# A change to a kernel

A Trainium2 kernel in raw Bass. Each change is traced through the code before it is run; then its result is given, and at the end why.

## The inputs

From the reference program:

~~~python
D_MODEL = 1024
BATCH = 1
SEQ = 512
DEPTH = 1
DEC_BATCH = 8
DEC_SEQ = 8
PAST_LEN = 4096
PAGE_SIZE = 128
D_MIX = D_MODEL
D_A = D_MIX // 2
D_B = D_MIX - D_A
GROUP_DIM = 64
N_GROUPS_A = D_A // GROUP_DIM
N_GROUPS_B = D_B // GROUP_DIM
CONV_A = 3
CONV_B = 31
IN_COLS = 3 * D_A + 2 * D_B
N_EXPERT_GROUPS = 4
EXPERTS_PER_GROUP = 8
N_EXPERTS = N_EXPERT_GROUPS * EXPERTS_PER_GROUP
TOP_K_FINE = 2
D_EXPERT = D_MODEL // 4
RMS_EPS = 1e-6
LN_EPS = 1e-5
kernel_name = "hymba_conv_hier_moe_step"
_drawn_inputs = setup_inputs
def setup_inputs(seed: int = 0) -> dict:
    key = jax.random.key(seed)
    ks = jax.random.split(key, 24)
    f32 = jnp.float32
    nrm = lambda k, shape, s: jax.random.normal(k, shape, f32) * s
    return {
        "x_prompt": nrm(ks[0], (BATCH, SEQ, D_MODEL), 1.0),
        "x_sample": nrm(ks[1], (DEC_BATCH, DEC_SEQ, D_MODEL), 1.0),
        "state_conv_a": nrm(ks[2], (DEPTH, DEC_BATCH, CONV_A - 1, D_A), 1.0),
        "state_conv_b": nrm(ks[3], (DEPTH, DEC_BATCH, CONV_B - 1, D_B), 1.0),
        "g_mix": 1.0 + nrm(ks[4], (DEPTH, D_MODEL), 0.02),
        "w_in": nrm(ks[5], (DEPTH, D_MODEL, IN_COLS), D_MODEL ** -0.5),
        "conv_a_w": nrm(ks[6], (DEPTH, CONV_A, D_A), CONV_A ** -0.5),
        "conv_b_w": nrm(ks[7], (DEPTH, CONV_B, D_B), CONV_B ** -0.5),
        "conv_b_bias": nrm(ks[8], (DEPTH, D_B), 0.02),
        "ln_g": 1.0 + nrm(ks[9], (DEPTH, D_B), 0.02),
        "ln_b": nrm(ks[10], (DEPTH, D_B), 0.02),
        "w_out": nrm(ks[11], (DEPTH, D_MIX, D_MODEL), D_MIX ** -0.5),
        "g_ffn": 1.0 + nrm(ks[12], (DEPTH, D_MODEL), 0.02),
        "w_coarse": nrm(ks[13], (DEPTH, D_MODEL, N_EXPERT_GROUPS), D_MODEL ** -0.5),
        "b_coarse": nrm(ks[14], (DEPTH, N_EXPERT_GROUPS), 0.01),
        "w_fine": nrm(ks[15], (DEPTH, N_EXPERT_GROUPS, D_MODEL, EXPERTS_PER_GROUP), D_MODEL ** -0.5),
        "b_fine": nrm(ks[16], (DEPTH, N_EXPERT_GROUPS, EXPERTS_PER_GROUP), 0.01),
        "w_gate": nrm(ks[17], (DEPTH, N_EXPERTS, D_MODEL, D_EXPERT), D_MODEL ** -0.5),
        "w_up": nrm(ks[18], (DEPTH, N_EXPERTS, D_MODEL, D_EXPERT), D_MODEL ** -0.5),
        "w_down": nrm(ks[19], (DEPTH, N_EXPERTS, D_EXPERT, D_MODEL), D_EXPERT ** -0.5),
        "g_final": 1.0 + nrm(ks[20], (D_MODEL,), 0.02),
    }
def setup_inputs(seed=0):
    import zlib
    import numpy as np
    out = dict(_drawn_inputs(seed))
    spreads = {}
    factors = {'conv_b_bias': 3.144,
     'ln_g': 8.981,
     'ln_b': 3.759,
     'b_coarse': 11.549,
     'b_fine': 13.663,
     'g_final': 25.722,
     'g_ffn': 3.09}
    for name, (base, spread) in spreads.items():
        noise = np.random.default_rng([zlib.crc32(name.encode()), seed]).standard_normal(out[name].shape)
        drawn = base * np.exp(spread * noise) if base else spread * noise
        out[name] = __import__('jax').numpy.asarray(drawn.astype(out[name].dtype))
    for name, factor in factors.items():
        out[name] = (out[name] * factor).astype(out[name].dtype)
    return out
~~~

## The kernel

This version passes the check below. Parts that the changes do not touch are left out, as marked.

~~~python
import concourse.bass as bass
from concourse import mybir
from contextlib import ExitStack
D = 1024
P = 128
KC = D // P
SEQ = 512
NS, SL = 8, 8
NTOK = SEQ + NS * SL
NT = (NTOK + P - 1) // P
TROWS = [min(P, NTOK - t * P) for t in range(NT)]
CUT = [slice(0, 2 * P), slice(2 * P, NTOK)]
LEN = [2 * P, NTOK - 2 * P]
DA = 512
CC = DA // P
KA, KB = 3, 31
HA, HB = KA - 1, KB - 1
UA = HA + SEQ + NS * (HA + SL)
UB = HB + SEQ + NS * (HB + SL)
SA, SB = HA + SEQ, HB + SEQ
WA, WB = HA + SL, HB + SL
NG, EG = 4, 8
NE = NG * EG
F = 256
T = 64
NSLOT = 6
WR = 2 * NG + NE
NEVER = -3.0e38
NPAIR = NE // 2
NBLK = NPAIR + NE + (2 * NTOK - NE * (T // 2 + 1)) // T
NIDX = NBLK + 4
PAD = 2048
QR = NS * HB // 2
XN_DVE = 4
RMS_EPS, LN_EPS = 1e-6, 1e-5
def build_step(nc, a, out):
    fp32, bf16, fp16 = mybir.dt.float32, mybir.dt.bfloat16, mybir.dt.float16
    i32, u32 = mybir.dt.int32, mybir.dt.uint32
    ALU = mybir.AluOpType
    ACT = mybir.ActivationFunctionType
    AX = mybir.AxisListType
    y_prompt, y_sample, na_p, nb_p, na_s, nb_s = out
    ctx = ExitStack()
    with ctx:
        def sb(name, shape, dt=fp32):
            return ctx.enter_context(nc.sbuf_tensor(name, shape, dt))
        def sem(name):
            return ctx.enter_context(nc.semaphore(name))
        h2_dram = nc.dram_tensor("h2_rows", (NTOK, D), fp32, kind="Internal").ap()
        y_dram = nc.dram_tensor("y_rows", (2 * NTOK, D), fp32, kind="Internal").ap()
        y_half = y_dram.rearrange("r (h d) -> (r h) d", h=2)
        PART = KC * F
        RX = sb("region_x", [P, NT * D])
        RH = sb("region_h", [P, NT * D])
        RW = sb("region_w", [P, 5 * KC * DA])
# ... lines 56 to 60 left out
        hT = RH[:, 0:KC * NTOK].rearrange("p (k n) -> p k n", k=KC)
        x1 = RH[:, :].rearrange("p (t d) -> p t d", t=NT)
        SEC = KC * DA
        sec = {n: RW[:, i * SEC:(i + 1) * SEC].rearrange("p (k n) -> p k n", k=KC)
               for i, n in enumerate(["vb", "gb", "c", "va", "b"])}
        w_out_sb = RW[:, 0:2 * SEC].rearrange("p (k n) -> p k n", k=KC)
        places = [(SLOT0, 0, SLOT0, 2 * PART),
# ... lines 68 to 86 left out
        gffn = ub_t[:, 0:D]
        gfin = ub_t[:, 0:D]
        stage = [RX[0:T, 0:D], RX[T:P, 0:D]]
        xT = z_t[:, 2 * PART:2 * PART + KC * T].rearrange("p (k n) -> p k n", k=KC)
        yblk = [ua_t[:, 3 * P + b * D // 2:3 * P + (b + 1) * D // 2] for b in range(2)]
        sg_m = ua_t[:, 0:P]
        hid = ua_t[:, P:2 * P]
        hidT = ua_t[:, 2 * P:3 * P]
        yg = [[(SLOT0 if k == 0 else RW)[:, t * D:(t + 1) * D] for t in range(NT)] for k in range(2)]
        ident = sb("ident", [P, P])
        lnmean = sb("lnmean", [P, P])
        before = sb("before", [P, P], bf16)
        onesb = sb("onesb", [P, P], bf16)
        pst = sb("pst", [P, DA])
        prow = pst[0:KB + KA + 3, :]
        grow = sb("grow", [2 * KC, P])
        par = sb("par", [P, CC * (KB + KA + 3)])
        gains = sb("gains", [P, 2 * KC])
        gmix, gffn_k = gains[:, 0:KC], gains[:, KC:2 * KC]
        sa_rows = sb("sa_rows", [NS * HA, DA])
        sb_rows = sb("sb_rows", [P, 2 * DA])
        st_b = sb_rows
        xrow = sb_rows[0:T, :]
        st_p = pst
        hist_b = sb("hist_b", [P, CC * NS * HB])[:, :].rearrange("p (c n) -> p c n", c=CC)
        hist_a = sb("hist_a", [P, CC * NS * HA])[:, :].rearrange("p (c n) -> p c n", c=CC)
        wr = sb("wr", [P, KC * WR])
        rbias = sb("rbias", [P, WR])
        small = sb("small", [P, 64])
        lg = sb("lg", [P, NT * WR])
        RTW = 900
        rt = sb("rt", [P, RTW])
        rti = sb("rti", [P, 160], i32)
        rtu = sb("rtu", [P, 32 + 8 * NT], u32)
        maskb = sb("maskb", [P, NT * NE], bf16)
        gidx = sb("gidx", [T, NIDX], u32)
        sidx = sb("sidx", [P, NIDX], u32)
        gcol = sb("gcol", [T, 2], u32)
        scol = sb("scol", [P, 2], u32)
        bound = sb("bound", [1, NE + 4], i32)
        PAIRS, ODD, LASTP = NE + 1, NE + 2, NE + 3
        eps_rms, eps_ln = small[:, 60:61], small[:, 61:62]
        carry = sb("carry", [P, 4])[:, :]
        NCON = 22 + 2 * CC
        NP = KB + KA + 3
        parv = par[:, :].rearrange("p (c n) -> p c n", c=CC)
        def wB(c, j):
            return parv[:, c, j:j + 1]
        def wA(c, j):
            return parv[:, c, KB + j:KB + j + 1]
        ps = [ctx.enter_context(nc.psum_tensor(f"bank{i}", [P, 512], fp32)) for i in range(8)]
# ... lines 138 to 150 left out
        s_sq1 = sem("s_sq1")
        s_rms1, s_rms2, s_rms3, s_lnsd = sem("s_rms1"), sem("s_rms2"), sem("s_rms3"), sem("s_lnsd")
        s_xn = sem("s_xn")
        s_xT = sem("s_xT")
# ... lines 155 to 200 left out
        s_gi = sem("s_gi")
        s_si = sem("s_si")
        s_stage = sem("s_stage")
        s_gath = [sem(f"s_gath{b}") for b in range(2)]
        s_xt_ps = sem("s_xt_ps")
        s_xt = sem("s_xt")
        s_gu = sem("s_gu")
        s_silu = sem("s_silu")
        s_hid = sem("s_hid")
        s_hT_ps = sem("s_hT_ps")
        s_hidT = sem("s_hidT")
        s_down = sem("s_down")
        s_yc = sem("s_yc")
        s_ysc = [sem(f"s_ysc{b}") for b in range(2)]
        s_mv = sem("s_mv")
        s_wexp = [[sem(f"s_wexp{i}_{n}") for n in ("gate", "up", "down")] for i in range(NSLOT)]
        s_yg = [[sem(f"s_yg{k}_{t}") for t in range(NT)] for k in range(2)]
        s_sq3 = sem("s_sq3")
        s_fin1, s_fin = sem("s_fin1"), sem("s_fin")
        s_rstd3, s_scaled = sem("s_rstd3"), sem("s_scaled")
        s_norm = [sem(f"s_norm{t}") for t in range(NT)]
        s_out = sem("s_out")
        at = [0]
        def col(n):
            at[0] += n
            return rt[:, at[0] - n:at[0]]
        iota32, iotaq, rplace = col(NE), col(NBLK), col(P)
        iota16, groupof = col(NPAIR), col(NE)
        row_f = col(2 * NT)
        halfp = col(1)
        pgr, ngm, w12 = col(NT), col(NT), col(2 * NT)
        sbase = col(NE)
        pfx = [col(16 + NE), col(16 + NE)]
        pick2 = col(4 * NE)
        v8 = col(8 * NT)
        e4, barred, masked, dlt = col(NG * NT), col(NE), col(NE), col(NT)
        mark = col(2)
        low32, sgn, sgnq, lower = col(2 * NT), col(2 * NT), col(2 * NT), col(2 * NT)
# ... lines 239 to 242 left out
        def coli(n):
            ati[0] += n
            return rti[:, ati[0] - n:ati[0]]
# ... lines 246 to 254 left out
        def two(v, t):
            return v[:, 2 * t:2 * t + 2]
        def ranks(t):
            bank = 6 + min(t, NT - 1) % 2
            return ps[bank][:, 64 + t * NE:64 + (t + 1) * NE]
        def place_rows(engine, t):
            for i in (2 * t, 2 * t + 1):
                ins = engine.tensor_scalar(ohr[:, i, :], rplace, rplf[:, i:i + 1], row_f[:, i:i + 1],
                                           ALU.is_equal, ALU.mult)
            return ins
        lgv = lg[:, :].rearrange("p (t n) -> p t n", t=NT)
        wrv = wr[:, :].rearrange("p (k n) -> p k n", k=KC)
        def sample(ap, start, width, lo, n):
            return ap[:, start:start + NS * width].rearrange("p (s w) -> p s w", s=NS)[:, :, lo:lo + n]
        block = ctx.enter_context(nc.Block())
        @block.sync
        def _(sp):
            xp, xs = a["x_prompt"][0], a["x_sample"].rearrange("s l d -> (s l) d")
            def rows_of(t):
                return xp[t * P:(t + 1) * P, :] if t < NT - 1 else xs[:, :]
            def load_x(t):
                sp.dma_start(x_in[0:TROWS[t], t, :], rows_of(t)).then_inc(s_x[t], 16)
            cols = {"b": 0, "c": 1, "va": 2, "vb": 3, "gb": 4}
            w_in = a["w_in"][0].rearrange("(k p) n -> p k n", p=P)
            def load_vb(lo, hi, done):
                sp.dma_start(sec["vb"][:, lo:hi, :], w_in[:, lo:hi, cols["vb"] * DA:(cols["vb"] + 1) * DA]).then_inc(done, 16)
            for t in range(2):
                load_x(t)
# ... lines 283 to 302 left out
            def load_part(i, part, e):
                dst = slot_dn[i] if part == 2 else slot_gu[i][:, part * PART:(part + 1) * PART]
                sp.dma_start(dst, parts[part][:, bass.ds(e, 1), :].rearrange("p e n -> p (e n)"))\
                  .then_inc(s_wexp[i][part], 16)
            def load_expert(i, e):
                for part in range(3):
                    load_part(i, part, e)
# ... lines 310 to 321 left out
            for t in range(NT):
                sp.dma_start(x1[0:TROWS[t], t, :], rows_of(t)).then_inc(s_xr, 16)
            sp.wait_ge(s_cb, 1)
            load_part(0, 2, 0)
# ... lines 326 to 343 left out
            def reload(it, i):
                last = sp.value_load(bound[0:1, bass.ds(it * NSLOT + (i + 1 - NSLOT), 1)],
                                     min_val=1, max_val=NBLK)
                for part in range(3):
                    if part == 0:
                        sp.wait_ge(s_gu, last)
                    if part == 2:
                        sp.wait_ge(s_down, last)
                    load_part(i, part, it * NSLOT + i)
# ... lines 353 to 358 left out
            odd = sp.value_load(bound[0:1, ODD:ODD + 1], min_val=0, max_val=1)
            sp.wait_ge(s_ysc[1], pairs * 16)
            sp.wait_ge(s_ysc[0], (pairs + odd) * 16)
            for t in range(NT):
                for k in range(2):
                    sp.dma_start(yg[k][t][0:TROWS[t], :], y_dram[k * NTOK + t * P:k * NTOK + t * P + TROWS[t], :])\
                      .then_inc(s_yg[k][t], 16)
            for t in range(NT):
                dst = y_prompt[0, t * P:(t + 1) * P, :] if t < NT - 1 else y_sample.rearrange("s l d -> (s l) d")
                sp.wait_ge(s_norm[t], 1)
                sp.dma_start(dst, x1[0:TROWS[t], t, :]).then_inc(s_out, 16)
            sp.wait_ge(s_hout, 16 * 5)
            sp.wait_ge(s_out, 16 * NT)
        @block.scalar
        def _(act):
            def rms(at, n, t, squared, done):
                act.wait_ge(squared, t + 1)
                nc.scalar.activation(small[0:n, at + 24 + t:at + 25 + t], small[0:n, at + t:at + t + 1], ACT.Sqrt,
                                     scale=1.0 / D, bias=eps_rms[0:n, :]).then_inc(done, 1)
            for i, name in enumerate(("g_mix", "g_ffn")):
                act.dma_start(grow[i * KC:(i + 1) * KC, :], a[name][0].rearrange("(k p) -> k p", p=P)).then_inc(s_gmix, 16)
# ... lines 380 to 382 left out
            for t in range(NT):
# ... lines 384 to 387 left out
                nc.scalar.activation(sqj[0:n, :], x_in[0:n, t, :], ACT.Square,
                                     accum_out=small[0:n, t:t + 1]).then_inc(s_sq1, 1)
                rms(0, n, t, s_sq1, s_rms1)
            for t in range(XN_DVE, NT):
# ... lines 392 to 396 left out
            def evac(i, bank, dst, func):
                act.wait_ge(s_chunk, i + 1)
                for j in range(2):
                    ins = nc.scalar.activation(dst[:, CUT[j]], ps[2 * bank + j][:, 0:LEN[j]], func)
                ins.then_inc(s_evac, 1)
# ... lines 402 to 419 left out
            for c in range(CC):
# ... lines 421 to 424 left out
                if c == 1:
                    act.wait_ge(s_hist, 3)
                    nc.scalar.activation(st_p[0:HB, :], ps[6][0:HB, :], ACT.Copy)
                    nc.scalar.activation(st_b[0:QR, 0:DA], ps[7][0:QR, :], ACT.Copy).then_inc(s_histc, 1)
                if c == 3:
                    act.wait_ge(s_var, 1)
                    for j in range(2):
                        nc.scalar.activation(rs[:, CUT[j]], ps[6 + j][:, 0:LEN[j]], ACT.Sqrt, bias=eps_ln).then_inc(s_lnsd, 1)
                if c:
                    act.wait_ge(s_za, c)
                evac(2 * CC + 3 * c + 2, 2, st[4], ACT.Copy)
                if c == 1:
                    act.wait_ge(s_hist, 4)
                    nc.scalar.activation(st_b[0:QR, DA:2 * DA], ps[6][0:QR, :], ACT.Copy).then_inc(s_histc, 1)
                if c == 2:
                    for k in range(CC):
                        act.wait_ge(s_dev, k + 1)
                        nc.scalar.activation(sq[:, k, :], z[:, CC + k, :], ACT.Square).then_inc(s_sqb, 1)
            for j in range(2):
                for k in range(CC):
                    act.wait_ge(s_zn, j * CC + k + 1)
                    nc.scalar.activation(z[:, CC + k, CUT[j]], z[:, CC + k, CUT[j]], ACT.Silu,
                                         scale=parv[:, k, KB + KA + 1:KB + KA + 2],
                                         bias=parv[:, k, KB + KA + 2:KB + KA + 3]).then_inc(s_zb, 1)
            act.wait_ge(s_var, 1)
            act.dma_start(gffn, a["g_ffn"].to_broadcast([P, D])).then_inc(s_gf, 16)
            for t in range(NT):
                n = TROWS[t]
                act.wait_ge(s_x1, 2 * t + 2)
                if t >= 2:
                    act.wait_ge(s_h2d[t % 2], 16 * (t // 2))
                nc.scalar.activation(h2[0:n, t % 2, :], x1[0:n, t, :], ACT.Square,
                                     accum_out=small[0:n, 8 + t:9 + t]).then_inc(s_sq2, 1)
                rms(8, n, t, s_sq2, s_rms2)
                if t:
                    act.wait_ge(s_lg, t)
                for j in range(2):
                    act.wait_ge(s_x1t, 2 * t + j + 1)
                    nc.scalar.activation(x1T[:, 4 * j:4 * j + 4, 0:n],
                                         ps[4 + j][:, 0:4 * n].rearrange("p (k n) -> p k n", k=4), ACT.Copy)\
                      .then_inc(s_x1T, 1)
                act.wait_ge(s_h2, t + 1)
                act.dma_start(h2_dram[t * P:t * P + n, :], h2[0:n, t % 2, :]).then_inc(s_h2d[t % 2], 16)
            act.wait_ge(s_histc, 4)
            act.dma_start(gfin, a["g_final"].rearrange("(l d) -> l d", l=1).to_broadcast([P, D])).then_inc(s_gfin, 16)
            act.dma_start(nb_p[0, 0], st_p[0:HB, :]).then_inc(s_hout, 16)
            act.dma_start(na_s[0].rearrange("s j c -> (s j) c"), st_p[32:32 + NS * HA, :]).then_inc(s_hout, 16)
# ... lines 472 to 478 left out
            act.wait_ge(s_tab, 1)
            pairs = act.value_load(bound[0:1, PAIRS:PAIRS + 1], min_val=NPAIR // 2, max_val=NBLK // 2)
            odd = act.value_load(bound[0:1, ODD:ODD + 1], min_val=0, max_val=1)
            def tokens_out(n):
                act.wait_ge(s_xt_ps, n)
                nc.scalar.activation(xT[:, :, :].rearrange("p k n -> p (k n)"), ps[0][:, :], ACT.Copy).then_inc(s_xt, 1)
            def block_of(q, b):
                act.wait_ge(s_gu, q * 2 + (b + 1))
                nc.scalar.activation(sg_m, ps[1][:, 0:P], ACT.Silu).then_inc(s_silu, 1)
                tokens_out(q * 2 + (b + 2))
                act.wait_ge(s_down, q * 2 + (b + 1))
                if not isinstance(q, int):
                    act.wait_ge(s_ysc[b], q * 16)
                nc.scalar.activation(yblk[b], ps[3][:, :], ACT.Copy).then_inc(s_yc, 1)
            tokens_out(1)
            for b in range(2):
                block_of(0, b)
            with act.Fori(1, pairs) as q:
                for b in range(2):
                    block_of(q, b)
            with act.If(odd > 0):
                block_of(pairs, 0)
            nc.scalar.activation(small[:, 62:63], eps_rms, ACT.Sqrt)
            for t in range(NT):
                n = TROWS[t]
                act.wait_ge(s_fin, t + 1)
                nc.scalar.activation(yg[0][t][0:n, :], x1[0:n, t, :], ACT.Square,
                                     accum_out=small[0:n, 16 + t:17 + t]).then_inc(s_sq3, 1)
                rms(16, n, t, s_sq3, s_rms3)
                if t < NT - 1:
                    act.wait_ge(s_rstd3, t + 1)
                    nc.scalar.activation(x1[0:n, t, :], x1[0:n, t, :], ACT.Copy,
                                         scale=small[0:n, 40 + t:41 + t]).then_inc(s_scaled, 1)
        @block.gpsimd
        def _(pool):
            pool.memset(eps_rms, RMS_EPS).then_inc(s_eps, 1)
            pool.memset(ident[:, :], 0.0).then_inc(s_const0, 1)
            pool.memset(before[:, :], 1.0).then_inc(s_const0, 1)
            pool.memset(lnmean[:, :], 1.0 / DA).then_inc(s_const, 1)
            pool.memset(onesb[:, :], 1.0).then_inc(s_const, 1)
            for c in range(CC):
                pool.memset(ub[:, c, 0:HB], 0.0).then_inc(s_const, 1)
                pool.memset(ua[:, c, 0:HA], 0.0).then_inc(s_const, 1)
            pool.memset(lg[:, :], 0.0).then_inc(s_const, 1)
            pool.memset(rbias[:, NG:2 * NG], NEVER).then_inc(s_const, 1)
            pool.memset(wrv[:, :, NG:2 * NG], 0.0).then_inc(s_const, 1)
            pool.memset(carry, 0.0).then_inc(s_const, 1)
            pool.memset(nbi[:, 0:16], 0).then_inc(s_const, 1)
            for v in pfx:
                pool.memset(v[:, 0:16], 0.0).then_inc(s_const, 1)
            pool.memset(bound[0:1, 0:1], 0).then_inc(s_const, 1)
            pool.memset(gidx[:, NBLK:NIDX], PAD).then_inc(s_const, 1)
            pool.memset(eps_ln, LN_EPS).then_inc(s_const, 1)
            H = T // 4
            halves = rplace.rearrange("p (k h a b) -> p k h a b", k=2, h=2, a=H)
            rows_lower, rows_upper = halves[:, :, 0, :, :], halves[:, :, 1, :, :]
            for v, pat, base, mul in ((iota32, [[1, NE]], 0, 0), (iotaq, [[1, NBLK]], 1, 0),
# ... lines 536 to 540 left out
                pool.iota(v, pattern=pat, base=base, channel_multiplier=mul,
                          allow_small_or_imprecise_dtypes=True).then_inc(s_const, 1)
            pool.wait_ge(s_const0, 2)
            pool.affine_select(out=ident[:, :], in_=ident[:, :], compare_op=ALU.not_equal, fill=1.0,
                               base=0, pattern=[[-1, P]], channel_multiplier=1).then_inc(s_const, 1)
            pool.affine_select(out=before[:, :], in_=before[:, :], compare_op=ALU.is_gt, fill=0.0,
# ... lines 547 to 562 left out
            for c in range(CC):
# ... lines 564 to 572 left out
                if c:
                    pool.wait_ge(s_za, c)
                pool.tensor_scalar(tA[:, 0:n3], ua[:, c, 0:n3], wA(c, 0), None, ALU.mult).then_inc(s_pa, 1)
                pool.tensor_scalar(tB[:, 0:n3], ua[:, c, 1:1 + n3], wA(c, 1), None, ALU.mult).then_inc(s_pa, 1)
                pool.wait_ge(s_pa, base + 2)
                pool.tensor_tensor(tA[:, 0:n3], tA[:, 0:n3], tB[:, 0:n3], ALU.add).then_inc(s_pa, 1)
                pool.wait_ge(s_pa, base + 3)
                pool.tensor_scalar(tB[:, 0:n3], ua[:, c, 2:2 + n3], wA(c, 2), None, ALU.mult).then_inc(s_pa, 1)
                pool.wait_ge(s_pa, base + 4)
                pool.tensor_tensor(tA[:, 0:n3], tA[:, 0:n3], tB[:, 0:n3], ALU.add).then_inc(s_pa, 1)
# ... lines 583 to 592 left out
            pool.memset(RX[:, 0:D], 0.0).then_inc(s_stage, 1)
            pool.wait_ge(s_tab, 1)
            pool.wait_ge(s_stage, 1)
            for i in range(2):
                pool.wait_ge(s_h2d[i], 16 * ((NT + 1 - i) // 2))
            def fetch(b, rows):
                pool.indirect_dma_start(stage[b], None, h2_dram[:, :],
                                        bass.IndirectOffsetOnAxis(ap=rows, axis=0),
                                        bounds_check=NTOK - 1, oob_is_err=False).then_inc(s_gath[b], 16)
            for b in range(2):
                fetch(b, gidx[:, b:b + 1])
            pairs = pool.value_load(bound[0:1, PAIRS:PAIRS + 1], min_val=NPAIR // 2, max_val=NBLK // 2)
            odd = pool.value_load(bound[0:1, ODD:ODD + 1], min_val=0, max_val=1)
            def gather(g, b):
                pool.tensor_copy(gcol[:, b:b + 1], gidx[:, bass.ds(g, 1)]).then_inc(s_gi, 1)
                pool.wait_ge(s_gi, g - 1)
                pool.tensor_tensor(carry[:, 0:1], carry[:, 1:2], carry[:, 1:2], ALU.add)
                fetch(b, gcol[:, b:b + 1])
            def scatter(g, b):
                pool.wait_ge(s_yc, g + 2)
                pool.tensor_copy(scol[:, b:b + 1], sidx[:, bass.ds(g, 1)]).then_inc(s_si, 1)
                pool.wait_ge(s_si, g + 1)
                pool.tensor_tensor(carry[:, 2:3], carry[:, 1:2], carry[:, 1:2], ALU.add)
                pool.indirect_dma_start(y_half, bass.IndirectOffsetOnAxis(ap=scol[:, b:b + 1], axis=0),
                                        yblk[b], None,
                                        bounds_check=4 * NTOK - 1, oob_is_err=False).then_inc(s_ysc[b], 16)
            for g in range(2, 4):
                pool.wait_ge(s_mv, g - 1)
                gather(g, g % 2)
            with pool.Fori(0, pairs) as h:
                for b in range(2):
                    pool.wait_ge(s_mv, h * 2 + (b + 3))
                    gather(h * 2 + (b + 4), b)
                    scatter(h * 2 + b, b)
            with pool.If(odd > 0):
                scatter(pairs * 2, 0)
            for t in range(NT - 1):
                pool.wait_ge(s_scaled, t + 1)
                pool.tensor_tensor(x1[:, t, :], x1[:, t, :], gfin, ALU.mult).then_inc(s_norm[t], 1)
        @block.vector
        def _(dve):
            done = [0]
            def link(ins):
                done[0] += 1
                ins.then_inc(s_dve, 1)
                dve.wait_ge(s_dve, done[0])
            dve.wait_ge(s_const, NCON)
            nc.vector.tensor_copy(row_f, rowi)
            link(nc.vector.tensor_scalar(nblki, parti, T.bit_length() - 1, None, ALU.arith_shift_right))
            link(nc.vector.tensor_copy(halfp, nblki))
            def rstd(at, n, t):
                c = small[0:n, at + 24 + t:at + 25 + t]
                link(nc.vector.reciprocal(c, c))
            def gain_in(t):
                n = TROWS[t]
                dve.wait_ge(s_xT, t + 1)
                for j in range(2):
                    ins = nc.vector.tensor_tensor(hT[:, 4 * j:4 * j + 4, t * P:t * P + n],
                                                  ps[4 + 2 * (t % 2) + j][:, 0:4 * n].rearrange("p (k n) -> p k n", k=4),
                                                  gmix[:, 4 * j:4 * j + 4].unsqueeze(2).to_broadcast([P, 4, n]), ALU.mult)
                ins.then_inc(s_hT, 1)
            def norm_in(t):
                n = TROWS[t]
                dve.wait_ge(s_rms1, t + 1)
                if t >= XN_DVE:
                    c = small[0:n, 24 + t:25 + t]
                    nc.vector.reciprocal(c, c).then_inc(s_rstd1, 1)
                    return
                rstd(0, n, t)
                if t >= 2:
                    dve.wait_ge(s_xT, t - 1)
                nc.vector.tensor_scalar(xn[0:n, t % 2, :], x_in[0:n, t, :], small[0:n, 24 + t:25 + t], None,
                                        ALU.mult).then_inc(s_xn, 1)
            norm_in(0)
# ... lines 667 to 679 left out
            def conv(ins):
                done_conv[0] += 1
                ins.then_inc(s_conv, 1)
                return done_conv[0]
# ... lines 684 to 713 left out
            def add_chunks(v, ready):
                for k in (0, 2):
                    ready(k + 2)
                    ins = nc.vector.tensor_tensor(sq[:, k, :], v(k), v(k + 1), ALU.add)
                link(ins)
                return nc.vector.tensor_tensor(sq[:, 0, :], sq[:, 0, :], sq[:, 2, :], ALU.add)
            add_chunks(lambda k: z[:, CC + k, :], lambda k: None).then_inc(s_cb, 1)
            dve.wait_ge(s_mu, 1)
            for k in range(CC):
# ... lines 723 to 735 left out
            def logits(t):
                n = TROWS[t]
                dve.wait_ge(s_lg, t + 1)
                nc.vector.scalar_tensor_tensor(out=lgv[0:n, t, :], in0=ps[6 + t % 2][0:n, 0:WR], scalar=small[0:n, 32 + t:33 + t],
                                               in1=rbias[0:n, :], op0=ALU.mult, op1=ALU.add).then_inc(s_lgc, 1)
# ... lines 741 to 764 left out
            def some(v, t, k):
                return v[:, 2 * t:2 * (t + k)]
            def rank_sum(t, at=0):
                return nc.vector.tensor_tensor(pick2[:, at * 2 * NE:(at + 1) * 2 * NE].rearrange("p (k e) -> p k e", k=2),
                                               ohe[:, 2 * t:2 * t + 2, :],
                                               ranks(t).unsqueeze(1).to_broadcast([P, 2, NE]), ALU.mult)
            def rank_of(t, k=1):
                return nc.vector.tensor_reduce(some(rankf, t, k),
                                               pick2[:, 0:2 * k * NE].rearrange("p (k e) -> p k e", e=NE), AX.X, ALU.add)
            def split(t, k=1):
                nc.vector.tensor_scalar(some(qrel, t, k), some(ranki, t, k), T.bit_length() - 1, None, ALU.arith_shift_right)
                return nc.vector.tensor_scalar(some(rpl, t, k), some(ranki, t, k), T - 1, None, ALU.bitwise_and)
            def shifted(t, k=1):
                return nc.vector.tensor_scalar(some(ranki, t, k), some(rankf, t, k), float(T // 2), None, ALU.add)
            def halve(t, k=1):
                nc.vector.tensor_tensor(some(sgnq, t, k), some(qrel, t, k), some(sgn, t, k), ALU.mult)
                return nc.vector.scalar_tensor_tensor(out=some(lower, t, k), in0=some(qrel, t, k), scalar=0.0,
                                                      in1=some(low32, t, k), op0=ALU.is_equal, op1=ALU.mult)
            def placed(t, k=1):
                return nc.vector.tensor_tensor(some(rplf, t, k), some(rpl, t, k), some(lower, t, k), ALU.subtract)
            def place(t):
                dve.wait_ge(s_rank, t + 1)
                rank_sum(t).then_inc(s_ranked, 1)
                dve.wait_ge(s_ranked, t + 1)
                link(rank_of(t))
                link(shifted(t))
                link(split(t))
                link(halve(t))
                placed(t).then_inc(s_place, 1)
# ... lines 794 to 849 left out
            for t in (NT - 2, NT - 1):
                place_rows(nc.vector, t).then_inc(s_placel, 1)
            nc.vector.tensor_scalar(bound[0:1, PAIRS:PAIRS + 1], nblki[0:1, :], 1, None, ALU.arith_shift_right)
            nc.vector.tensor_scalar(bound[0:1, ODD:ODD + 1], nblki[0:1, :], 1, None, ALU.bitwise_and)
            link(nc.vector.tensor_scalar(pairi[0:1, :], nblki[0:1, :], 1, None, ALU.arith_shift_right))
            nc.vector.tensor_scalar(bound[0:1, LASTP:LASTP + 1], pairi[0:1, :], -1, None, ALU.add)
            dve.wait_ge(s_inv, 1)
            nc.vector.tensor_scalar(vge[0:T, :], ps[0][0:T, 0:NBLK], float(PAD - NTOK), -float(NTOK), ALU.is_le, ALU.mult)
            link(nc.vector.tensor_scalar(vrow, ps[0][:, 0:NBLK], -1.0, float(PAD), ALU.mult, ALU.add))
            nc.vector.tensor_scalar(sidx[:, 0:NBLK], vrow, 2.0, halfp, ALU.mult, ALU.add)
            link(nc.vector.tensor_tensor(gidx[:, 0:NBLK], vrow[0:T, :], vge[0:T, :], ALU.add))
            nc.vector.memset(mark[:, 0:1], 1.0).then_inc(s_yc, 1)
            nc.vector.memset(mark[:, 1:2], 1.0).then_inc(s_tab, 1)
            dve.wait_ge(s_ex, 2)
            link(nc.vector.tensor_reduce(pgr, e4.rearrange("p (t g) -> p t g", g=NG), AX.X, ALU.add))
            link(nc.vector.tensor_scalar(ngm, dlt, 1.0, None, ALU.add))
            link(nc.vector.tensor_tensor(pgr, pgr, ngm, ALU.mult))
            link(nc.vector.reciprocal(w12[:, 0:NT], pgr))
            link(nc.vector.tensor_tensor(w12[:, NT:2 * NT], w12[:, 0:NT], dlt, ALU.mult))
            dve.wait_ge(s_tab, 1)
            pairs = dve.value_load(bound[0:1, PAIRS:PAIRS + 1], min_val=NPAIR // 2, max_val=NBLK // 2)
            odd = dve.value_load(bound[0:1, ODD:ODD + 1], min_val=0, max_val=1)
            def move(q, b):
                dve.wait_ge(s_gath[b], q * 16 + 16)
                if not isinstance(q, int) or b:
                    dve.wait_ge(s_xt_ps, q * 2 + b)
                nc.vector.tensor_copy(xrow.rearrange("r (k p) -> r k p", k=KC),
                                      stage[b].rearrange("r (p k) -> r k p", k=KC)).then_inc(s_mv, 1)
            def block_of(q, b):
                dve.wait_ge(s_silu, q * 2 + (b + 1))
                nc.vector.tensor_tensor(hid, sg_m, ps[1][:, P:2 * P], ALU.mult).then_inc(s_hid, 1)
                dve.wait_ge(s_hT_ps, q * 2 + (b + 1))
                nc.vector.tensor_copy(hidT, ps[2][:, 0:P]).then_inc(s_hidT, 1)
                move(q + 1, b)
            dve.wait_ge(s_hout, 16 * 5)
            move(0, 0)
            move(0, 1)
            with nc.vector.Fori(0, pairs) as q:
                for b in range(2):
                    block_of(q, b)
            with nc.vector.If(odd > 0):
                block_of(pairs, 0)
            dve.wait_ge(s_gfin, 16)
            def rstd_out(t):
                c = small[0:TROWS[t], 40 + t:41 + t]
                dve.wait_ge(s_rms3, t + 1)
                nc.vector.reciprocal(c, c).then_inc(s_rstd3, 1)
            for t in range(NT):
                n = TROWS[t]
                xt = x1[0:n, t, :]
                for k in range(2):
                    dve.wait_ge(s_yg[k][t], 16)
                    ins = nc.vector.scalar_tensor_tensor(out=xt, in0=yg[k][t][0:n, :],
                                                         scalar=w12[0:n, k * NT + t:k * NT + t + 1],
                                                         in1=xt, op0=ALU.mult, op1=ALU.add)
                    if k == 0:
                        ins.then_inc(s_fin1, 1)
                        if t:
                            rstd_out(t - 1)
                        dve.wait_ge(s_fin1, t + 1)
                ins.then_inc(s_fin, 1)
            rstd_out(NT - 1)
            dve.wait_ge(s_rstd3, NT)
            nc.vector.scalar_tensor_tensor(out=xt, in0=xt, scalar=small[0:n, 40 + t:41 + t], in1=gfin[0:n, :],
                                           op0=ALU.mult, op1=ALU.mult).then_inc(s_norm[t], 1)
        @block.tensor
        def _(pe):
            mm = nc.tensor.matmul
            tr = nc.tensor.transpose
            pe.wait_ge(s_const, NCON)
            def keep_busy(n, bank=5):
                for _ in range(n):
                    mm(ps[bank][:, :], onesb[:, :], ident[:, :].bitcast(bf16)[:, 0:2 * P].unsqueeze(1)
                       .to_broadcast([P, 2, 2 * P]), start=True, stop=True)
            keep_busy(8, 3)
            pe.wait_ge(s_gmix, 32)
            tr(ps[0][:, 0:2 * KC], grow[:, :], ident[0:2 * KC, 0:2 * KC]).then_inc(s_gT, 1)
            def params():
                pe.wait_ge(s_par, 16 * 8)
                for c in range(CC):
                    for i in range(2):
                        at = (c % 2) * NS * HB + i * QR
                        tr(ps[2 + c // 2][:, at:at + QR], sb_rows[0:QR, i * DA + c * P:i * DA + (c + 1) * P], ident[0:QR, 0:QR])
                pe.wait_ge(s_hT, NT - 1)
                for c in range(CC):
                    cs = slice(c * P, (c + 1) * P)
                    tr(ps[6][:, c * NP:(c + 1) * NP], prow[:, cs], ident[0:NP, 0:NP])
                    ins = tr(ps[6][:, 256 + c * NS * HA:256 + (c + 1) * NS * HA], sa_rows[:, cs], ident[0:NS * HA, 0:NS * HA])
                ins.then_inc(s_pT, 1)
            def x_transpose(t):
                n = TROWS[t]
                pe.wait_ge(s_xn, t + 1)
                if t >= 2:
                    pe.wait_ge(s_hT, t - 1)
                for k in range(KC):
                    ins = tr(ps[4 + 2 * (t % 2) + k // 4][:, (k % 4) * n:(k % 4 + 1) * n], xn[0:n, t % 2, k * P:(k + 1) * P],
                             ident[0:n, 0:n])
                ins.then_inc(s_xT, 1)
            def half_chunk(name, c, bank, j, ks):
                for k in ks:
                    ins = mm(ps[2 * bank + j][:, 0:LEN[j]], sec[name][:, k, c * P:(c + 1) * P],
                             hT[:, k, CUT[j]], start=(k == 0), stop=(k == KC - 1))
                return ins
            def chunk(name, c, bank):
                for k in range(KC):
                    for j in range(2):
                        ins = mm(ps[2 * bank + j][:, 0:LEN[j]], sec[name][:, k, c * P:(c + 1) * P],
                                 hT[:, k, CUT[j]], start=(k == 0), stop=(k == KC - 1))
                ins.then_inc(s_chunk, 1)
# ... lines 959 to 978 left out
            def rows_out(bank, n, src):
                for c in range(CC):
                    ins = tr(ps[bank][0:n, c * P:(c + 1) * P], src(c), ident[:, :])
                ins.then_inc(s_hist, 1)
# ... lines 983 to 1029 left out
            def x1_transpose(t):
                n = TROWS[t]
                if t == 0:
                    pe.wait_ge(s_evac, 5 * CC)
                for j in range(2):
                    pe.wait_ge(s_x1, 2 * t + j + 1)
                    if t:
                        pe.wait_ge(s_x1T, 2 * t + j - 1)
                    for k in range(4 * j, 4 * j + 4):
                        ins = tr(ps[4 + j][:, (k % 4) * n:(k % 4 + 1) * n], x1[0:n, t, k * P:(k + 1) * P], ident[0:n, 0:n])
                    ins.then_inc(s_x1t, 1)
            def logits(t):
                n = TROWS[t]
                if t >= 2:
                    pe.wait_ge(s_lgc, t - 1)
                    pe.wait_ge(s_ranked, t - 1)
                else:
                    pe.wait_ge(s_histc, 4)
                for k in range(KC):
                    if k % 4 == 0:
                        pe.wait_ge(s_x1T, 2 * t + k // 4 + 1)
                    ins = mm(ps[6 + t % 2][0:n, 0:WR], x1T[:, k, 0:n], wrv[:, k, :], start=(k == 0), stop=(k == KC - 1))
                ins.then_inc(s_lg, 1)
            def rank(t):
                pe.wait_ge(s_mask, t + 1)
                for v in ((t, NT) if t == NT - 1 else (t,)):
                    for u in range(t + 1):
                        n = TROWS[u]
                        ins = mm(ranks(v), (before if u == v else onesb)[0:n, :],
                                 maskb[0:n, u * NE:(u + 1) * NE], start=(u == 0), stop=(u == t))
                ins.then_inc(s_rank, 1)
# ... lines 1061 to 1104 left out
            H = T // 2
            def tokens(k0, k1):
                for k in range(k0, k1):
                    ins = tr(ps[0][:, k * T:(k + 1) * T], xrow[:, k * P:(k + 1) * P], ident[0:T, 0:T])
                return ins
            def block_of(g, halves, turn):
                pe.wait_ge(s_xt, g + 1)
                for k in range(KC):
                    for h in range(2):
                        if halves[0] == halves[1]:
                            ins = mm(ps[1][h * T:(h + 1) * T, 0:2 * P].rearrange("p (w f) -> p w f", w=2), xT[:, k, :],
                                     wgu[halves[0]][:, :, k, h, :], start=(k == 0), stop=(k == KC - 1))
                            continue
                        for half, i in enumerate(halves):
                            r0 = h * T + half * H
                            ins = mm(ps[1][r0:r0 + H, 0:2 * P].rearrange("p (w f) -> p w f", w=2),
                                     xT[:, k, half * H:(half + 1) * H],
                                     wgu[i][:, :, k, h, :], start=(k == 0), stop=(k == KC - 1))
                ins.then_inc(s_gu, 1)
                pe.wait_ge(s_mv, g + 2)
                mm(ps[5][0:32, 0:1], onesb[:, 0:32], onesb[:, 0:1], start=True, stop=True)
                tokens(0, KC // 2)
                pe.wait_ge(s_hid, g + 1)
                tr(ps[2][:, 0:P], hid, ident[:, :]).then_inc(s_hT_ps, 1)
                tokens(KC // 2, KC).then_inc(s_xt_ps, 1)
                pe.wait_ge(s_hidT, g + 1)
                pe.wait_ge(s_yc, g + 1)
                for i in sorted(set(halves)):
                    pe.wait_ge(s_wexp[i][2], turn * 16 + 16)
                for c in range(F // P):
                    for quarter in range(4):
                        r0, h = quarter % 2 * H, quarter // 2
                        ins = mm(ps[3][quarter * H:(quarter + 1) * H, :], hidT[:, c * T + r0:c * T + r0 + H],
                                 wdn[halves[quarter % 2]][:, c, h * 512:(h + 1) * 512],
                                 start=(c == 0), stop=(c == F // P - 1))
                ins.then_inc(s_down, 1)
            keep_busy(18)
            pe.wait_ge(s_tab, 1)
            pe.wait_ge(s_mv, 1)
            tokens(0, KC).then_inc(s_xt_ps, 1)
            def pair(it, i):
                e = it * NSLOT + i
                first = pe.value_load(bound[0:1, bass.ds(e, 1)], min_val=0, max_val=NBLK - 1)
                after = pe.value_load(bound[0:1, bass.ds(e + 1, 1)], min_val=1, max_val=NBLK)
                end = pe.value_load(bound[0:1, bass.ds(e + 2, 1)], min_val=1, max_val=NBLK)
                for part in range(2):
                    pe.wait_ge(s_wexp[i][part], it * 16 + 16)
                with pe.If(after > first + 1):
                    with pe.Fori(first, after - 1) as g:
                        block_of(g, (i, i), it)
                for part in range(2):
                    pe.wait_ge(s_wexp[i + 1][part], it * 16 + 16)
                block_of(after - 1, (i, i + 1), it)
                with pe.If(end > after):
                    with pe.Fori(after, end) as g:
                        block_of(g, (i + 1, i + 1), it)
            with pe.Fori(0, NE // NSLOT) as it:
                for i in range(0, NSLOT, 2):
                    pair(it, i)
            for i in range(0, NE % NSLOT, 2):
                pair(NE // NSLOT, i)
_INS = ["x_prompt", "x_sample", "state_conv_a", "state_conv_b", "g_mix", "w_in", "conv_a_w", "conv_b_w",
        "conv_b_bias", "ln_g", "ln_b", "w_out", "g_ffn", "w_coarse", "b_coarse", "w_fine", "b_fine",
        "w_gate", "w_up", "w_down", "g_final"]
_OUTS = [(1, SEQ, D), (NS, SL, D), (1, 1, HA, DA), (1, 1, HB, DA), (1, NS, HA, DA), (1, NS, HB, DA)]
def kernel(**inputs):
    import numpy as _np
    import concourse.bacc as _bacc
    from concourse import mybir as _mybir
    from concourse.bass_utils import run_bass_kernel_spmd as _run
    nc = _bacc.Bacc("TRN2", target_bir_lowering=False, num_devices=1)
    arrays, args, outs = {}, {}, []
    for name in _INS:
        v = _np.ascontiguousarray(inputs[name])
        arrays[f"in_{name}"] = v
        args[name] = nc.dram_tensor(f"in_{name}", v.shape, _mybir.dt.from_np(v.dtype), kind="ExternalInput").ap()
    for i, shape in enumerate(_OUTS):
        outs.append(nc.dram_tensor(f"out_{i}", shape, _mybir.dt.float32, kind="ExternalOutput").ap())
    build_step(nc, args, outs)
    r = _run(nc, [arrays], core_ids=[0])
    return tuple(r.results[0][f"out_{i}"] for i in range(len(_OUTS)))
~~~

## The check

Each version is built for the chip and then run in the instruction-level simulator with its race detector on. The run must end, and the outputs must be finite and agree with the reference within bounds. A version can fail by a data race, a semaphore race, a deadlock, NaN or inf, wrong values, a read of memory that it has not written, or a refusal by the build. The simulator fills memory that was never written with NaN and refuses most reads of bytes that still belong to an earlier tile.

## Change 1, to the kernel above

~~~diff
--- before.py
+++ after.py
@@ -32,6 +32,7 @@
 PAD = 2048
 QR = NS * HB // 2
 XN_DVE = 4
+BY_PE = (1, 3)
 RMS_EPS, LN_EPS = 1e-6, 1e-5
 def build_step(nc, a, out):
     fp32, bf16, fp16 = mybir.dt.float32, mybir.dt.bfloat16, mybir.dt.float16
@@ -108,6 +109,7 @@
         st_b = sb_rows
         xrow = sb_rows[0:T, :]
         st_p = pst
+        diag = [[pst[:, (2 * i + k) * P:(2 * i + k + 1) * P] for k in range(2)] for i in range(len(BY_PE))]
         hist_b = sb("hist_b", [P, CC * NS * HB])[:, :].rearrange("p (c n) -> p c n", c=CC)
         hist_a = sb("hist_a", [P, CC * NS * HA])[:, :].rearrange("p (c n) -> p c n", c=CC)
         wr = sb("wr", [P, KC * WR])
@@ -217,7 +219,8 @@
         s_yg = [[sem(f"s_yg{k}_{t}") for t in range(NT)] for k in range(2)]
         s_sq3 = sem("s_sq3")
         s_fin1, s_fin = sem("s_fin1"), sem("s_fin")
-        s_rstd3, s_scaled = sem("s_rstd3"), sem("s_scaled")
+        s_rstd3, s_diag, s_comb = sem("s_rstd3"), sem("s_diag"), sem("s_comb")
+        s_sqhalf, s_eps3 = sem("s_sqhalf"), sem("s_eps3")
         s_norm = [sem(f"s_norm{t}") for t in range(NT)]
         s_out = sem("s_out")
         at = [0]
@@ -501,14 +504,22 @@
             nc.scalar.activation(small[:, 62:63], eps_rms, ACT.Sqrt)
             for t in range(NT):
                 n = TROWS[t]
-                act.wait_ge(s_fin, t + 1)
+                if t in BY_PE:
+                    i = BY_PE.index(t)
+                    act.wait_ge(s_comb, i + 1)
+                    nc.scalar.activation(yg[0][t][:, 512:D], ps[5 + 2 * i][:, :], ACT.Square,
+                                         accum_out=small[:, 8 + t:9 + t]).then_inc(s_sqhalf, 1)
+                    nc.scalar.activation(yg[0][t][:, 0:512], ps[4 + 2 * i][:, :], ACT.Square,
+                                         accum_out=small[:, 16 + t:17 + t]).then_inc(s_sq3, 1)
+                    act.wait_ge(s_sq3, t + 1)
+                    act.wait_ge(s_eps3, i + 1)
+                    nc.scalar.activation(small[:, 40 + t:41 + t], small[:, 16 + t:17 + t], ACT.Sqrt,
+                                         scale=1.0 / D, bias=small[:, 48 + t:49 + t]).then_inc(s_rms3, 1)
+                    continue
+                act.wait_ge(s_fin, t - sum(p < t for p in BY_PE) + 1)
                 nc.scalar.activation(yg[0][t][0:n, :], x1[0:n, t, :], ACT.Square,
                                      accum_out=small[0:n, 16 + t:17 + t]).then_inc(s_sq3, 1)
                 rms(16, n, t, s_sq3, s_rms3)
-                if t < NT - 1:
-                    act.wait_ge(s_rstd3, t + 1)
-                    nc.scalar.activation(x1[0:n, t, :], x1[0:n, t, :], ACT.Copy,
-                                         scale=small[0:n, 40 + t:41 + t]).then_inc(s_scaled, 1)
         @block.gpsimd
         def _(pool):
             pool.memset(eps_rms, RMS_EPS).then_inc(s_eps, 1)
@@ -608,27 +619,31 @@
                 pool.wait_ge(s_gi, g - 1)
                 pool.tensor_tensor(carry[:, 0:1], carry[:, 1:2], carry[:, 1:2], ALU.add)
                 fetch(b, gcol[:, b:b + 1])
-            def scatter(g, b):
-                pool.wait_ge(s_yc, g + 2)
+            def scatter(g, b, count):
+                pool.wait_ge(s_yc, count)
                 pool.tensor_copy(scol[:, b:b + 1], sidx[:, bass.ds(g, 1)]).then_inc(s_si, 1)
-                pool.wait_ge(s_si, g + 1)
+                pool.wait_ge(s_si, count)
                 pool.tensor_tensor(carry[:, 2:3], carry[:, 1:2], carry[:, 1:2], ALU.add)
                 pool.indirect_dma_start(y_half, bass.IndirectOffsetOnAxis(ap=scol[:, b:b + 1], axis=0),
                                         yblk[b], None,
                                         bounds_check=4 * NTOK - 1, oob_is_err=False).then_inc(s_ysc[b], 16)
+            pool.memset(scol[:, :], 0).then_inc(s_si, 1)
             for g in range(2, 4):
                 pool.wait_ge(s_mv, g - 1)
                 gather(g, g % 2)
-            with pool.Fori(0, pairs) as h:
+            with pool.Fori(0, pairs - 1) as h:
                 for b in range(2):
                     pool.wait_ge(s_mv, h * 2 + (b + 3))
                     gather(h * 2 + (b + 4), b)
-                    scatter(h * 2 + b, b)
+                    scatter(h * 2 + b, b, h * 2 + (b + 2))
+            for b in range(2):
+                scatter(pairs * 2 + (b - 2), b, pairs * 2 + b)
             with pool.If(odd > 0):
-                scatter(pairs * 2, 0)
-            for t in range(NT - 1):
-                pool.wait_ge(s_scaled, t + 1)
-                pool.tensor_tensor(x1[:, t, :], x1[:, t, :], gfin, ALU.mult).then_inc(s_norm[t], 1)
+                scatter(pairs * 2, 0, pairs * 2 + 2)
+            for i, t in enumerate(BY_PE):
+                pool.wait_ge(s_sqhalf, i + 1)
+                pool.tensor_scalar(small[:, 48 + t:49 + t], small[:, 8 + t:9 + t], 1.0 / D, RMS_EPS, ALU.mult, ALU.add)\
+                    .then_inc(s_eps3, 1)
         @block.vector
         def _(dve):
             done = [0]
@@ -880,38 +895,53 @@
                 nc.vector.tensor_tensor(hid, sg_m, ps[1][:, P:2 * P], ALU.mult).then_inc(s_hid, 1)
                 dve.wait_ge(s_hT_ps, q * 2 + (b + 1))
                 nc.vector.tensor_copy(hidT, ps[2][:, 0:P]).then_inc(s_hidT, 1)
-                move(q + 1, b)
             dve.wait_ge(s_hout, 16 * 5)
+            for i, t in enumerate(BY_PE):
+                for k in range(2):
+                    nc.vector.tensor_scalar(diag[i][k], ident[:, :], w12[:, k * NT + t:k * NT + t + 1], None,
+                                            ALU.mult).then_inc(s_diag, 1)
             move(0, 0)
             move(0, 1)
             with nc.vector.Fori(0, pairs) as q:
                 for b in range(2):
                     block_of(q, b)
+                    move(q + 1, b)
             with nc.vector.If(odd > 0):
                 block_of(pairs, 0)
             dve.wait_ge(s_gfin, 16)
-            def rstd_out(t):
-                c = small[0:TROWS[t], 40 + t:41 + t]
+            def add_rows(t, done):
+                n = TROWS[t]
+                for k in range(2):
+                    dve.wait_ge(s_yg[k][t], 16)
+                    if k:
+                        dve.wait_ge(s_fin1, done)
+                    nc.vector.scalar_tensor_tensor(out=x1[0:n, t, :], in0=yg[k][t][0:n, :],
+                                                   scalar=w12[0:n, k * NT + t:k * NT + t + 1],
+                                                   in1=x1[0:n, t, :], op0=ALU.mult, op1=ALU.add)\
+                        .then_inc(s_fin if k else s_fin1, 1)
+            def normed(t):
+                n = TROWS[t]
+                c = small[0:n, 40 + t:41 + t]
                 dve.wait_ge(s_rms3, t + 1)
                 nc.vector.reciprocal(c, c).then_inc(s_rstd3, 1)
-            for t in range(NT):
-                n = TROWS[t]
-                xt = x1[0:n, t, :]
-                for k in range(2):
-                    dve.wait_ge(s_yg[k][t], 16)
-                    ins = nc.vector.scalar_tensor_tensor(out=xt, in0=yg[k][t][0:n, :],
-                                                         scalar=w12[0:n, k * NT + t:k * NT + t + 1],
-                                                         in1=xt, op0=ALU.mult, op1=ALU.add)
-                    if k == 0:
-                        ins.then_inc(s_fin1, 1)
-                        if t:
-                            rstd_out(t - 1)
-                        dve.wait_ge(s_fin1, t + 1)
-                ins.then_inc(s_fin, 1)
-            rstd_out(NT - 1)
-            dve.wait_ge(s_rstd3, NT)
-            nc.vector.scalar_tensor_tensor(out=xt, in0=xt, scalar=small[0:n, 40 + t:41 + t], in1=gfin[0:n, :],
-                                           op0=ALU.mult, op1=ALU.mult).then_inc(s_norm[t], 1)
+                dve.wait_ge(s_rstd3, t + 1)
+                if t in BY_PE:
+                    i = BY_PE.index(t)
+                    for j in range(2):
+                        ins = nc.vector.scalar_tensor_tensor(out=x1[:, t, j * 512:(j + 1) * 512], in0=ps[4 + 2 * i + j][:, :],
+                                                             scalar=c, in1=gfin[:, j * 512:(j + 1) * 512],
+                                                             op0=ALU.mult, op1=ALU.mult)
+                else:
+                    ins = nc.vector.scalar_tensor_tensor(out=x1[0:n, t, :], in0=x1[0:n, t, :], scalar=c, in1=gfin[0:n, :],
+                                                         op0=ALU.mult, op1=ALU.mult)
+                ins.then_inc(s_norm[t], 1)
+            add_rows(0, 1)
+            normed(0)
+            add_rows(2, 2)
+            normed(1)
+            add_rows(4, 3)
+            for t in (2, 3, 4):
+                normed(t)
         @block.tensor
         def _(pe):
             mm = nc.tensor.matmul
@@ -1163,6 +1193,18 @@
                     pair(it, i)
             for i in range(0, NE % NSLOT, 2):
                 pair(NE // NSLOT, i)
+            pe.wait_ge(s_diag, 2 * len(BY_PE))
+            for i, t in enumerate(BY_PE):
+                for j in range(2):
+                    mm(ps[4 + 2 * i + j][:, :], ident[:, :], x1[:, t, j * 512:(j + 1) * 512], start=True, stop=False)
+            keep_busy(18, 1)
+            for i, t in enumerate(BY_PE):
+                for k in range(2):
+                    pe.wait_ge(s_yg[k][t], 16)
+                    for j in range(2):
+                        ins = mm(ps[4 + 2 * i + j][:, :], diag[i][k], yg[k][t][:, j * 512:(j + 1) * 512],
+                                 start=False, stop=(k == 1))
+                ins.then_inc(s_comb, 1)
 _INS = ["x_prompt", "x_sample", "state_conv_a", "state_conv_b", "g_mix", "w_in", "conv_a_w", "conv_b_w",
         "conv_b_bias", "ln_g", "ln_b", "w_out", "g_ffn", "w_coarse", "b_coarse", "w_fine", "b_fine",
         "w_gate", "w_up", "w_down", "g_final"]
~~~

### Trace

1. Hunks in order.
 - `BY_PE = (1, 3)`; `diag` is four [128,128] fp32 views filling `pst` (512 columns).
 - Semaphores: `s_scaled` goes; `s_diag`, `s_comb`, `s_sqhalf`, `s_eps3` come.
 - ACT tail: t = 1, 3 square halves from `ps[5+2i]` and `ps[4+2i]`, with sums in `small` columns 8+t and 16+t and a bias in 48+t. The scaling copy is removed.
 - Pool: `scatter` takes `count`; `scol` gets a memset; the loop ends at `pairs - 1`, with two peeled scatters; the gain multiplies go; two bias computations come.
 - DVE: `move` leaves `block_of`; `diag` is built; the tail becomes `add_rows`/`normed`.
 - PE: residual and weighted sums go into banks 4 to 7, with `keep_busy(18, 1)` between.

2. Can `diag` overwrite `pst` while it is still needed? Its contents, as `st_p`, leave through output DMAs such as `act.dma_start(nb_p[0, 0], st_p[0:HB, :])`. The diag writes follow `dve.wait_ge(s_hout, 16 * 5)`. `sp` also ends on 16*5, so 80 is the whole count and all five output DMAs have landed. The `prow` transposes are much earlier than those copies. Widths: block (1,1) covers columns 384 to 511, inside DA = 512. `w12` is produced under `link`, which waits after each instruction, so the scalar operand is not stale.

3. Gather and move counts after the loop is shortened. Fetches are g = 0, 1, then 2, 3, then h*2+b+4 for h = 0..pairs-2, so the last is 2*pairs+1. Each `s_gath[b]` therefore ends at 16*(pairs+1). The last DVE move is `move(q + 1, b)` at q = pairs-1, which waits `pairs*16 + 16`: equal. With pairs = 8, gathers are 0..17 and each stage receives nine. First loop trip h = 0, b = 0: gather 4 waits `s_mv` 3, so block 2 has left stage 0. Last trip h = 6, b = 1: gather 17 waits `s_mv` 16, which means block 15 has left stage 1. `s_gi` waits g-1, and gather g is increment g-1.

4. Does PE starve on the odd block, which no longer has a move? Moves total 2 + 2*pairs. PE's block g = 2*pairs waits `s_mv` at g+2 = 2*pairs+2: exactly met. It transposes `xrow` for block 2*pairs+1, supplied by `move(pairs, 1)`. ACT's `tokens_out` there needs `s_xt_ps` = 2*pairs+2; PE gives one initial increment plus 2*pairs+1 blocks: equal. Without an odd block, the last PE block needs 2*pairs+1, also available. `move(pairs, 1)` needs `s_xt_ps` 2*pairs+1, which PE reaches after block 2*pairs-1, whose own wait needs only `move(pairs, 0)`. No cycle forms.

5. Scatter counts. The memset raises `s_si` to 1; the copy for g raises it to g+2, and `wait_ge(s_si, count)` has count = g+2. Loop: h*2+b+2 for g = h*2+b. Peeled: g = 2*pairs+b-2, count 2*pairs+b. Odd: g = 2*pairs, count 2*pairs+2. For pairs = 8 the sequence is g = 0..13, then 14, 15, then 16, each once. `s_yc` starts at 1 from the mark memset, so g+2 names the finished block. Reuse of `scol[:, b]` comes after ACT's `s_ysc[b]` wait and its following `s_yc`. NBLK = 49 gives peeled indices 14 to 47 and an odd index of at most 48, inside NIDX = 53. The memset and copy touch the same bytes, and the memset is complete before the first copy: `pool.wait_ge(s_gi, g - 1)` in gather 2 is met by a `gcol` copy that Pool issued after the memset.

6. SP's tail still waits `s_ysc[1]` pairs*16 and `s_ysc[0]` (pairs+odd)*16, matching the scatters. The `yg` loads therefore follow all expert work and all `y_dram` writes.

7. Banks 4 to 7 at the PE tail. Could an earlier reader still be in one? The `x1T` reads by ACT in 4 and 5 were met by PE's final `s_x1T` wait of 10 in `logits`. DVE's logits and rank reads in 6 and 7 precede the `diag` instructions, and PE waits `s_diag` 4, which has exactly four increments. The one-column matmul on bank 5 is PE's own. For `keep_busy(18, 1)`, bank 1 is last read by Silu and then by the `hid` multiply; PE waits `s_hid` in its last block, and `s_hid` follows `s_silu`. Closed for banks 1 and 4 to 7.

8. Accumulation: four groups stay open at once. The Trainium skill's PSUM page says that `first_mm` clears bits over the bank containing the output and its written quadrants. Here each group owns a whole bank, [128,512] fp32 = 2 KiB, and `keep_busy` starts in bank 1. So `start=False` adds onto ident.T @ x1. `diag.T @ yg` is w * yg row by row, with w column k*5+t. Tiles 1 and 3 are full 128-row tiles, so no unwritten row is multiplied by zero into the sum. In the tail, no DVE write touches `x1[:, 1]` or `x1[:, 3]` before `normed`.

9. ACT for t = 1: `s_comb` 1 sits on the last matmul of i = 0; the skill's TensorE page says MATMULs complete in program order, so banks 4 and 5 are complete and `yg[0][1]` is free as scratch. Column 9 gets the upper half's sum, column 17 the lower's. Pool computes column 49 = upper/D + eps after `s_sqhalf` 1; ACT waits `s_sq3` 2 and `s_eps3` 1, then takes sqrt(lower/D + column 49): the right RMS. Old column 9 was read only by ACT's earlier rms2. For t = 3 the columns are 11, 19, 51, 43 and the banks 6, 7, with counts 2, 4, 2. Columns 48 to 52 meet no printed use. Every operand of the added Pool op is SBUF, as its lack of a PSUM port demands.

10. Remaining ACT waits: t = 0 needs `s_fin` 1, t = 2 needs 2-1+1 = 2, t = 4 needs 4-2+1 = 3. `add_rows` runs for 0, 2, 4, giving 1, 2, 3; `s_fin1` thresholds are 1, 2, 3. `s_rms3` and `s_rstd3` run in t order 0..4 and `normed` asks t+1 in that order. DVE waits on `normed(1)` only after `add_rows(2)`; ACT's t = 1 depends on PE, Pool and SP, none of which waits on DVE's tail. `normed(2)` to `normed(4)` follow `add_rows(4, 3)`. No cycle.

11. `normed` for t = 1: the reciprocal is followed by its `s_rstd3` wait before `scalar=c` is read. Each instruction has one PSUM input and one SBUF tensor, within the one-PSUM-input rule. `s_rms3` shows that ACT's bank reads and PE's `x1` reads are over. The store waits `s_norm[t]`, raised by the second half; the skill's VectorE page describes a drain between operations, though not as a data-visibility fence, so what protects the first half is that ACT/DVE queues are strict FIFO and it precedes the instruction that raises `s_norm[t]`. For t = 0, 2, 4, `x1` is read by Square before `s_rms3`, and the second product was ordered by `s_fin`. `gfin` is covered by `s_gfin`.

12. No fault remains on the printed lines. The riskiest new access is the final use of banks 4 to 7 with delayed accumulation, closed by `pe.wait_ge(s_diag, 2 * len(BY_PE))`, by separate banks and by `s_comb`. The shortened gather stream matches its moves exactly. Left-out lines leave some residual doubt about semaphore and register totals. The forecast is a pass.

Verdict before the run: it passes the check (chance of passing: 87 in 100).

### Result

The version passed the check. It also gave the right result on a Trainium2 chip.

## Why change 1 passed

A near version failed with a data race:

~~~text
PsumBankConflict: PSUM bank conflict (core 0): PE WRITE(bank0) and the earlier Activation READ(bank0) both use PSUM bank 0, partitions 0-31, and nothing orders them: the earlier instruction is Activation instruction #205 and engine PE is only synchronized with Activation instructions through #204.
Prior Instruction I-625 : ACT Activation wait:S[s_xt_ps]>=R[Activation_tmp_622] out=[dt.float32@z_set+4096:[[4608, 128], [1, 512]]] in=[dt.float32@bank0_set:[[512, 128], [1, 512]], 0, 1, 0] func=ActivationFunctionType.Copy  update:S[s_xt]++1
[cut]
~~~

From that version to this one:

~~~diff
--- before.py
+++ after.py
@@ -1198,5 +1198,5 @@
                 for j in range(2):
                     mm(ps[4 + 2 * i + j][:, :], ident[:, :], x1[:, t, j * 512:(j + 1) * 512], start=True, stop=False)
-            keep_busy(18, 0)
+            keep_busy(18, 1)
             for i, t in enumerate(BY_PE):
                 for k in range(2):
~~~

The most fragile place is `keep_busy(18, 1)`, because it writes a bank that other engines used in the last expert block.

In that block, ACT reads bank 1 for Silu and DVE reads it for `hid`. The multiply follows `s_silu`, and PE runs `pe.wait_ge(s_hid, g + 1)` before leaving the block. Both reads are therefore finished before the filler.

Bank 0 has no such closing wait. After Silu, `tokens_out` copies `ps[0]` and raises `s_xt`. PE waits on `s_xt` only at the start of a next block, and after the last block none follows. `s_diag` does not help, since `diag` is built before the block loop. The `s_yg` waits, reached through the scatters, come only after the filler.

The near version's message fits. I-625 is the `xT` copy reading bank 0, it updates `s_xt`, and PE is synchronized only through #204, likely that block's Silu. The PE writer is not printed in full; it is likely a `keep_busy(18, 0)` matmul, as that bank argument is the only difference.

The deciding rule is in the message and on the PSUM page: two engines' accesses to one bank and quadrant must be ordered.

The trace in hindsight. The forecast was right. Step 7 decided it: "PE waits `s_hid` in its last block, and `s_hid` follows `s_silu`" clears bank 1, and the near run shows that bank 0 lacked this.

Step 10 is false in "none of which waits on DVE's tail": SP runs `sp.wait_ge(s_norm[t], 1)`, and DVE's `normed` raises it. SP issues all the `yg` loads first, so no cycle follows. The gather, move, scatter and tail counts agree on recount.

Step 2's total of five output DMAs rests partly on left-out lines. Step 12 ranks banks 4 to 7 as riskiest; the near run points to the filler's bank. The pass settles the doubt about semaphore and register totals.

To carry over. When filler matmuls are added after a loop, check for the chosen PSUM bank that PE has waited on the last iteration's final reader: a wait at the start of the next iteration no longer covers it.
